# A change to a kernel

A Trainium2 kernel in Tile. Each change is traced through the code before it is run; then its result is given, and at the end why.

## The inputs

From the reference program:

~~~python
D_MODEL = 1024
BATCH = 1
SEQ = 256
DEPTH = 2
MLA_HEADS = 8
MLA_Q_RANK = 512
MLA_KV_RANK = 256
MLA_NOPE = 128
MLA_ROPE = 64
MLA_V = 128
ROPE_THETA = 10000.0
Q_BLOCK = 128
NSA_HEADS = 16
NSA_GROUPS = 4
NSA_DK = 96
NSA_DV = 64
CMP_LEN = 32
CMP_STRIDE = 16
SEL_BLOCK = 64
SEL_TOPN = 16
WINDOW = 512
NSA_Q_BLOCK = 64
N_BRANCH = 3
FORCE = 1e6
REL_BUCKETS = 32
REL_MAX_DIST = 128
D_FF = 2816
N_EXPERTS = 8
TOP_K = 2
D_FF_EXPERT = 3584
MOE_BLOCK = 256
LN_EPS = 1e-5
RMS_EPS = 1e-6
kernel_name = 'hybrid_mla_nsa_deepnorm_moe'
~~~

The reference program's inputs, by name, type and shape:

~~~text
x: float32 [1, 256, 1024]
mla_w_in: float32 [1, 1024, 832]
mla_q_norm: float32 [1, 512]
mla_w_q_up: float32 [1, 512, 1536]
mla_kv_norm: float32 [1, 256]
mla_w_kv_up: float32 [1, 256, 2048]
mla_w_out: float32 [1, 1024, 1024]
nsa_w_in: float32 [1, 1024, 3504]
nsa_cmp_pe_k: float32 [1, 32, 96]
nsa_cmp_w1_k: float32 [1, 32, 96, 96]
nsa_cmp_w2_k: float32 [1, 96, 96]
nsa_cmp_pe_v: float32 [1, 32, 64]
nsa_cmp_w1_v: float32 [1, 32, 64, 64]
nsa_cmp_w2_v: float32 [1, 64, 64]
nsa_w_out: float32 [1, 1024, 1024]
rel_bias: float32 [32, 16]
ffn_w_gate: float32 [1, 1024, 2816]
ffn_w_up: float32 [1, 1024, 2816]
ffn_w_down: float32 [1, 2816, 1024]
moe_w_router: float32 [1, 1024, 8]
moe_w_gate: float32 [1, 8, 1024, 3584]
moe_w_up: float32 [1, 8, 1024, 3584]
moe_w_down: float32 [1, 8, 3584, 1024]
ln_mix_g: float32 [2, 1024]
ln_mix_b: float32 [2, 1024]
ln_ffn_g: float32 [2, 1024]
ln_ffn_b: float32 [2, 1024]
~~~

## The kernel

This version passes the check below. Parts that the changes do not touch are left out, as marked.

~~~python
import math
from collections import deque
from contextlib import ExitStack
import concourse.bass as bass
import concourse.tile as tile
from concourse import mybir
F32 = mybir.dt.float32
F32R = mybir.dt.float32r
I32 = mybir.dt.int32
AF = mybir.ActivationFunctionType
ALU = mybir.AluOpType
AX = mybir.AxisListType
# ... lines 13 to 18 left out
FE = 3584
FF = 2816
NJ = FE // 512
def body(tc, a, out, tap=None, upto=9):
# ... lines 23 to 25 left out
    ctx.enter_context(tc.manual_schedule(engines={mybir.EngineType.PE}))
    man = ctx.enter_context(ExitStack())
    man.enter_context(tc.manual_schedule(engines={mybir.EngineType.DVE, mybir.EngineType.Activation, mybir.EngineType.Pool}))
    cp = ctx.enter_context(tc.tile_pool(name="const", bufs=1))
    st = ctx.enter_context(tc.tile_pool(name="stream", bufs=1))
    xp = ctx.enter_context(tc.tile_pool(name="xs", bufs=1))
# ... lines 32 to 35 left out
    def nm(p):
        uid[0] += 1
        return f"{p}{uid[0]}"
    def f(ap):
        return ap.bitcast(F32)
# ... lines 41 to 47 left out
    def slot(pool_, tag, bufs=1):
        return lambda: pool_.tile([128, 2048], F32, tag=tag, bufs=bufs, name=nm("raw"))
# ... lines 50 to 86 left out
    def split_half(raw, i, own=None, later=False, done=None, n_=None):
# ... lines 88 to 98 left out
        def rest():
            (pool if later == "pool" else dve).tensor_tensor(lo[:, :h], src, f(hi[:, :h]), op=ALU.subtract)
            if done:
                done()
# ... lines 103 to 109 left out
        def w(k, c0=0, c1=None):
            return tuple(t[:, k % (na // 2), c0:nb if c1 is None else c1] for t in parts[k // (na // 2)])
# ... lines 112 to 121 left out
    plan, chunks, halves, ring, nload, last_in = [], {}, deque(), deque(), [0], {}
# ... lines 123 to 130 left out
    def add(key, src, shape, uses, own=None, auto=True, where="raw"):
# ... lines 132 to 140 left out
        chunks[key] = c
        halves.extend([(c, 0), (c, 1)])
    def fetch(c):
        assert all(z.whole[1] for z in c.prev), c.key
        c.raw = load(c.src, c.shape, c.where)
# ... lines 146 to 153 left out
    def pump(n=1, later=False):
        for _ in range(n):
            if not halves:
                return
            c, i = halves[0]
            if c.raw is None or c.blocked:
                return
            if c.own is None:
                if not free:
                    if ring[0][0].uses[ring[0][1]] > 0:
                        return
                    free.append(ring.popleft()[2])
                    if len(free) + len(ring) > ring_n[0]:
                        given.append(free.pop())
                        continue
                n_ = free.popleft()
                ring.append((c, i, n_))
            elif i == 0:
                c.own = c.own()
            halves.popleft()
            def done(c=c, i=i):
                c.whole[i] = True
                loads()
            c.parts[i] = split_half(c.raw, i, c.own, later, done, None if c.own else n_)
# ... lines 178 to 180 left out
        def w(k, c0=0, c1=None):
            i = k // (na // 2)
            while c.parts[i] is None:
                m = len(halves)
                pump()
                assert len(halves) < m, (key, k, halves[0][0].key, ring[0][0].key if ring else None)
            if not c.whole[i]:
                flush()
            c.uses[i] -= 1
            assert c.uses[i] >= 0, key
            return tuple(t[:, k % (na // 2), c0:nb if c1 is None else c1] for t in c.parts[i])
        return w
    ring_n, given = [HL], []
    auto = [True]
    def mm3(o, l, r, first, last):
        lh, ll = l
        rh, rl = r
        pe.matmul(o, lh, rh, start=first, stop=False)
        pe.matmul(o, lh, rl, start=False, stop=False)
        pe.matmul(o, ll, rh, start=False, stop=last)
        if auto[0]:
            pump()
    def sl(pair, *ix):
        return pair[0][ix], pair[1][ix]
    def now(thunks):
        for th in thunks:
            th()
    fq = deque()
    def fill(n):
        for _ in range(min(n, len(fq))):
            fq.popleft()()
    C = cp.tile([128, a["consts"].shape[1]], F32, name="consts")
    sp.dma_start(C[:, 0:128], a["consts"][:, 0:128])
    x0 = xp.tile([128, 2, D], F32, tag="xna", bufs=1, name="x0")
# ... lines 215 to 225 left out
    def own_x():
        return [xp.tile([128, 2048], F32R, tag=z, bufs=1, name=nm("wox")) for z in ("xTh", "xTl")]
# ... lines 228 to 230 left out
        return [xo.tile([128, 2048], F32R, tag="xe", bufs=2, name=nm("woe")) for _ in range(2)]
    def own_m():
        return [ep.tile([128, 2048], F32R, tag=z, bufs=1, name=nm("wom")) for z in ("y", "s2")]
# ... lines 234 to 239 left out
    for kp in range(4):
        add(("mo", kp), *rows(a["mla_w_out"][0], kp), 4, own_x if kp == 1 else None)
    def add_gu(i, own=None):
        for q, w in (("g", wg), ("u", wu)):
            add((q, i), w[:, :, i * 256:(i + 1) * 256], (8, 256), 8, own if q == "g" else None)
    def add_d(i, own=None):
        add(("d", i), *rows(a["ffn_w_down"][0], i), 4, own)
# ... lines 247 to 253 left out
    add(("vs",), wn[:, :, 2560:2816], (8, 256), 8)
    for i in range(2):
        add(("vg", i), wn[:, 4 * i:4 * i + 4, 3200:3504], (4, 304), 4, None if i else own_e)
# ... lines 257 to 259 left out
    cols = [(k, c, c0 + 128 * c) for k, c0, n in cols for c in range(n)]
    for i in range(0, len(cols), 2):
        for j, (k, c, c0) in enumerate(cols[i:i + 2]):
            ctile[k, c] = i // 2, j
        add(("ct", i // 2), [wn[:, :, c0:c0 + 128] for _, _, c0 in cols[i:i + 2]], (16, 128), 8)
    if len(cols) % 2:
        c = plan[-1]
        c.uses[1], c.whole[1] = 0, True
        halves.pop()
    for kp in range(4):
        add(("no", kp), *rows(a["nsa_w_out"][0], kp), 4, own_x if kp == 1 else None,
            where=["xnb", "lng", "raw", "raw"][kp])
    def moe_src(key):
        k, e, j, i = key[:4]
        if k == "md":
            if key[4:]:
# ... lines 276 to 279 left out
        v = a["moe_w_gate" if k == "mg" else "moe_w_up"][0, e].rearrange("(k p) n -> p k n", p=128)
        return v[:, 4 * i:4 * i + 4, j * 512:(j + 1) * 512], (4, 512)
    def moe_keys():
        prev = None
        for e in range(E):
            for j in range(NJ):
                for k in ("mg", "mu"):
                    yield from ((k, e, j, i) for i in range(2))
                if prev:
                    yield from (("md", *prev, i) for i in range(2))
                prev = e, j
        yield from (("md", *prev, i, 1) for i in range(2))
    first = [["four"] * 2] * 4 + ["raw"] * 5 + ["s1", "xe", "xTh", "xTl", "xna", "xe", "s2", "x3Tl", ["whi", "wlo"]]
    then = ["raw"] * 5 + ["s1", "xTh", "xTl", "xna", "s2", "x3Tl", ["whi", "wlo"]]
    keys = list(moe_keys())
    seq = first + then * 4 + (then + ["x3Th"]) * 30
    for n, key in enumerate(keys):
# ... lines 297 to 299 left out
        add(key, *moe_src(key), 4 if n < 4 else 2, own_m if n == 0 else None, auto=n >= len(first), where=where)
# ... lines 301 to 307 left out
    ident = off["ident"]
    trim = off["tri"]
    utri = off["utri"]
    iota = off["iota"]
# ... lines 312 to 322 left out
    def bc_load(g, b, p=None, tag="lng"):
        t = (p or xp).tile([128, 2, D], F32, tag=tag, bufs=1, name=nm("lng"))
# ... lines 325 to 327 left out
    def new_xT():
        return (xp.tile([128, 8, 256], F32R, tag="xTh", bufs=1, name=nm("xTh")),
                xp.tile([128, 8, 256], F32R, tag="xTl", bufs=1, name=nm("xTl")))
    def evac2(hi, lo, src, hv=None):
        act.copy(hi, src)
        dve.tensor_tensor(lo, src, f(hi), op=ALU.subtract)
    def transpose_x(xn, xT, t, kk, bank=None):
        p = (bank or pT)()
        for i in range(4):
            k = 4 * kk + i
            pe.transpose(p[:, i * 128:(i + 1) * 128], xn[:, t, k * 128:(k + 1) * 128], ident)
        evac2(*(z[:, 4 * kk:4 * kk + 4, t * 128:(t + 1) * 128] for z in xT), p.rearrange("p (k n) -> p k n", k=4))
    def rpow(o, i):
        pool.tensor_tensor(o, i, nhalf.to_broadcast(list(i.shape)) if i.shape[-1] > 1 else nhalf, op=ALU.pow)
    H = [slice(0, 512), slice(512, 1024)]
    def ln_sums():
        return xp.tile([128, 16], F32, tag="lnst", bufs=2, name=nm("lnst"))
    def ln_scr():
        return xp.tile([128, 512], F32, tag="lnsc", bufs=1, name=nm("lnsc"))
    def ln_square(sm, r, hf, scr):
        if hf == 0:
            dve.tensor_scalar(sm[:, 2:3], sm[:, 0:1], -2.0 / D, None, op0=ALU.mult)
        act.activation(scr, r[:, H[hf]], AF.Square, bias=sm[:, 2:3], accum_out=sm[:, 3 + hf:4 + hf])
    def ln_mean(sm):
        dve.tensor_scalar(sm[:, 5:6], sm[:, 0:1], sm[:, 1:2], -1.0 / D, op0=ALU.add, op1=ALU.mult)
        act.activation(sm[:, 6:7], sm[:, 5:6], AF.Square, bias=sm[:, 2:3], scale=-1.0)
    def ln_rstd(sm):
        dve.tensor_scalar(sm[:, 7:8], sm[:, 3:4], sm[:, 4:5], 1.0 / D, op0=ALU.add, op1=ALU.mult)
        dve.tensor_scalar(sm[:, 7:8], sm[:, 7:8], sm[:, 6:7], LN_EPS, op0=ALU.subtract, op1=ALU.add)
        rpow(sm[:, 8:9], sm[:, 7:8])
    def ln_gain(sm, r, z, g, hf):
        dve.scalar_tensor_tensor(z[:, H[hf]], r[:, H[hf]], sm[:, 5:6], g[:, H[hf]], op0=ALU.add, op1=ALU.mult)
    def ln_out(sm, z, b, hf):
        dve.scalar_tensor_tensor(z[:, H[hf]], z[:, H[hf]], sm[:, 8:9], b[:, H[hf]], op0=ALU.mult, op1=ALU.add)
    def ln_tile(xr, hsrc, xn, t, g, b):
        r = xn[:, t, :]
        sm = ln_sums()
        def s1():
            scr = ln_scr()
            for i, c in enumerate(H):
                dve.scalar_tensor_tensor(r[:, c], xr[:, t, c], ALPHA, hsrc[i], op0=ALU.mult, op1=ALU.add,
# ... lines 369 to 382 left out
    for kk in range(2):
        for t in range(2):
            transpose_x(x0, xT, t, kk, pT if kk else pA)
        pump(1)
# ... lines 387 to 392 left out
    def latent(j, k):
        o = krp[:64, :256] if j == 6 else lat[j][:, :256]
        mm3(o, get("win", k // 2)(k % 2, j * 128, min(j * 128 + 128, 832)), sl(xT, slice(None), k), k == 0, k == 7)
# ... lines 396 to 398 left out
    pump(2)
    auto[0] = False
    p = pT()
    pe.transpose(p[:, :6], gn, ident[:6, :6])
    dve.tensor_copy(gq, p[:, :6])
    for j in (6, 0, 1, 2, 3, 4, 5):
        for k in (6, 7):
            latent(j, k)
        if j == 6:
            act.copy(krl, krp[:64, :256])
# ... lines 409 to 412 left out
        dve.scalar_tensor_tensor(lT[1][:, j, :], p, gq[:, j:j + 1], f(lT[0][:, j, :]), op0=ALU.mult, op1=ALU.subtract)
        j0 = 4 * (j // 4)
        if j > j0:
            dve.tensor_tensor(sq[:, j0, :], sq[:, j0, :], sq[:, j, :], op=ALU.add)
    pump(3)
# ... lines 418 to 423 left out
    def q_rope(t):
        p = pA()
        for k in range(4):
            mm3(p, sl(lT, slice(None), k, slice(t * 128, t * 128 + 128)), get("qr")(k), k == 0, k == 3)
        pqr.append(p)
    def q_heads(c):
        def go(i2):
            p = pA()
            for i in range(2):
                for k in range(4):
                    mm3(p[:, i * 256:(i + 1) * 256], get("q", c)(k, (2 * i2 + i) * 128, (2 * i2 + i) * 128 + 128),
                        sl(lT, slice(None), k), k == 0, k == 3)
            return p, 4 * c + 2 * i2
        def put(p, h0):
            dve.tensor_tensor(qn[:, h0:h0 + 2, :], p.rearrange("p (i n) -> p i n", i=2),
                              rbc[:, 0, None, :].to_broadcast([128, 2, 256]), op=ALU.mult)
# ... lines 440 to 443 left out
    def rope_k():
# ... lines 445 to 447 left out
        dve.tensor_tensor(tm[:, :, 0, :], krv[:, :, 1, :], nsin, op=ALU.mult)
        dve.tensor_tensor(tm[:, :, 1, :], krv[:, :, 0, :], sin, op=ALU.mult)
        for t in range(2):
            dve.tensor_tensor(kc_[:, t], krv[:, t], cos[:, t, None, :].to_broadcast([128, 2, 32]), op=ALU.mult)
        for c in range(2):
            dve.tensor_tensor(kr2[:, :, c, :], kc_.rearrange("p t h n -> p t (h n)"),
                              tm.rearrange("p t h n -> p t (h n)"), op=ALU.add)
    def rope_kT():
        p = pT()
        for t in range(2):
            pe.transpose(p[:, t * 128:(t + 1) * 128], kr2[:, t].rearrange("p c n -> p (c n)"), ident)
        act.copy(krT, p[:, :256])
    rt = {}
    def rope_q(t):
# ... lines 462 to 465 left out
        dve.tensor_tensor(t1.rearrange("p (h n) -> p h n", h=16), qr[:, t, :].rearrange("p (h n) -> p h n", h=16),
                          cos[:, t, None, :].to_broadcast([128, 16, 32]), op=ALU.mult)
        dve.tensor_tensor(t2v[:, :, 0, :], qv[:, :, 1, :], nsin[:, t, None, :].to_broadcast([128, 8, 32]), op=ALU.mult)
        dve.tensor_tensor(t2v[:, :, 1, :], qv[:, :, 0, :], sin[:, t, None, :].to_broadcast([128, 8, 32]), op=ALU.mult)
        dve.tensor_tensor(t1, t1, t2, op=ALU.add)
        rt[t] = t1
    def rope_qT(t):
        p = pT()
        for c in range(4):
            pe.transpose(p[:, c * 128:(c + 1) * 128], rt[t][:, c * 128:(c + 1) * 128], ident)
        act.copy(qrT[:, :, t * 128:(t + 1) * 128], p.rearrange("p (c n) -> p c n", c=4))
    def kv_heads(c):
        def keys(hp):
            p = pA()
            for i in range(2):
                for k in range(2):
                    mm3(p[:, i * 256:(i + 1) * 256], get("kv", c)(k, (2 * hp + i) * 256, (2 * hp + i) * 256 + 128),
                        sl(lT, slice(None), 4 + k), k == 0, k == 1)
            h0 = 4 * c + 2 * hp
            dve.tensor_tensor(kn[:, h0:h0 + 2, :], p.rearrange("p (i n) -> p i n", i=2),
                              rbc[:, 1, None, :].to_broadcast([128, 2, 256]), op=ALU.mult)
        def vals(t):
            p = pA()
            for k in range(2):
                mm3(p.rearrange("p (i n) -> p i n", i=4), sl(lT, slice(None), 4 + k, slice(t * 128, t * 128 + 128)),
# ... lines 491 to 499 left out
    for q, (n, s2) in enumerate(((512.0, 192.0), (256.0, 1.0))):
        dve.tensor_scalar(rnat[:, q, :], psn[:, 2 * q:2 * q + 2], s2 / n, s2 * RMS_EPS, op0=ALU.mult, op1=ALU.add)
# ... lines 502 to 504 left out
    for t in range(2):
        pe.transpose(p[:, t * 64:(t + 1) * 64], krl[:, t * 128:(t + 1) * 128], ident[:64, :64])
    act.copy(kr, p[:, :128].rearrange("p (t n) -> p t n", t=2))
# ... lines 508 to 513 left out
    for q in range(2):
        for t in range(2):
            dve.tensor_scalar(dg[:, q, t, :], ident, rnat[:, q, t:t + 1], None, op0=ALU.mult)
    go, put = q_heads(0)
    pump(2)
# ... lines 519 to 522 left out
    act.copy(rbc, p.rearrange("p (q n) -> p q n", q=2))
    pq.append(go(1))
# ... lines 525 to 532 left out
    pump(2)
# ... lines 534 to 537 left out
    pump(2)
    g_ln, b_ln = bc_load(a["ln_mix_g"][0], a["ln_mix_b"][0])
    oT = tuple(xo.tile([128, 8, 256], F32R, tag="xe", bufs=2, name=nm("oT")) for _ in range(2))
    x1 = xp.tile([128, 2, D], F32, tag="xnb", bufs=1, name="x1")
    aS = {}
    BL = ((0, 0, 128), (1, 128, 256))
    def att_s(h0):
        ps = [pB(), pB()]
        for t, c0, nk in BL:
            for i, p in enumerate(ps):
                pe.matmul(p[:, c0:c0 + nk], qn[:, h0 + i, t * 128:t * 128 + 128], kn[:, h0 + i, :nk], start=True, stop=False)
            for i, p in enumerate(ps):
                c = slice(64 * i, 64 * i + 64)
                pe.matmul(p[:, c0:c0 + nk], qrT[c, h0 // 2, t * 128:t * 128 + 128], krT[c, :nk], start=False, stop=True)
        for i, p in enumerate(ps):
            sm_ = mp.tile([128, 384], F32, tag="s", bufs=3, name=nm("s"))
            nmx = mp.tile([128, 4], F32, tag="nmx", bufs=3, name=nm("nmx"))
            for t, c0, nk in BL:
                dve.tensor_tensor_reduce(sm_[:, c0:c0 + nk], p[:, c0:c0 + nk], trim[:, 256 - nk:], -1.0, 3e38,
                                         ALU.add, ALU.min, nmx[:, t:t + 1])
                act.activation(sm_[:, c0:c0 + nk], sm_[:, c0:c0 + nk], AF.Exp, bias=nmx[:, t:t + 1], scale=-1.0,
                               accum_out=nmx[:, 2 + t:3 + t])
            aS[h0 + i] = sm_, nmx
    def att_d(h):
# ... lines 562 to 564 left out
        for t, c0, nk in BL:
            dve.tensor_scalar(sm_[:, c0:c0 + nk], sm_[:, c0:c0 + nk], nmx[:, t:t + 1], None, op0=ALU.mult)
    def att_t(h):
        sm_, _ = aS.pop(h)
        p = pT()
        for b in range(3):
            pe.transpose(p[:, b * 128:(b + 1) * 128], sm_[:, b * 128:(b + 1) * 128], ident)
        pt_ = mp.tile([128, 384], F32, tag="pt", bufs=2, name=nm("ptT"))
        act.copy(pt_, p[:, :384])
        aS[h, 1] = pt_
    def att_v(h):
# ... lines 576 to 579 left out
        evac2(oT[0][:, h, :], oT[1][:, h, :], p[:, :256])
    def accum(acc, t, w, lhs, kp, nk, kks=(0, 1)):
        if acc[t] is None:
            acc[t] = [pA(), pA()]
        for kk in kks:
            k = 2 * kp + kk
            for hf in range(2):
                mm3(acc[t][hf], lhs(k, t * 128, t * 128 + 128), w(kk, hf * 512, hf * 512 + 512), k == 0, k == nk - 1)
    acc = [None, None]
    def cut(pair):
        return lambda k, c0, c1: (pair[0][:, k, c0:c1], pair[1][:, k, c0:c1])
    def wo(t, kp, kks=(0, 1)):
        accum(acc, t, get("mo", kp), cut(oT), kp, 8, kks)
    chunks["mo", 1].blocked = False
# ... lines 594 to 599 left out
    for h in range(8):
# ... lines 601 to 605 left out
        pump(2)
# ... lines 607 to 618 left out
    fp = fl.enter_context(tc.tile_pool(name="ffn", bufs=1))
    chunks["g", 0].blocked = chunks["g", 1].blocked = False
    wo(1, 1, (1,))
    pump(2)
    wo(0, 3)
    L = [ln_tile(x0, acc[t], x1, t, g_ln, b_ln) for t in range(2)]
    now(L[0])
    wo(1, 2)
    pump(2, 'pool')
# ... lines 628 to 641 left out
    pump(1)
    now(L[1][2:])
    pump(1)
# ... lines 645 to 648 left out
    def nat(q, i, t, ks=range(8)):
        if (i, t) not in pn:
            pn[i, t] = pB() if i == 0 else pA()
        c0 = 256 * (q == "u")
        for k in ks:
            mm3(pn[i, t][:, c0:c0 + 256], sl(xT, slice(None), k, slice(t * 128, t * 128 + 128)), get(q, i)(k),
                k == 0, k == 7)
    hn = {}
    def nat_h(i, t):
        p = pn.pop((i, t))
        sg = fp.tile([128, 256], F32, tag="sg", bufs=2, name=nm("sg"))
        hn[i, t] = fp.tile([128, 256], F32, tag="hh0", bufs=4, name=nm("hh"))
        act.activation(sg, p[:, :256], AF.Silu)
        dve.tensor_tensor(hn[i, t], sg, p[:, 256:], op=ALU.mult)
    def nat_T(i):
        hT = h_tiles()
        for t in range(2):
            p = pT()
            for c in range(2):
                pe.transpose(p[:, c * 128:(c + 1) * 128], hn[i, t][:, c * 128:(c + 1) * 128], ident)
            evac2(*(z[:, :, t * 128:(t + 1) * 128] for z in hT), p[:, :256].rearrange("p (c n) -> p c n", c=2))
        return hT
# ... lines 671 to 679 left out
    auto[0] = True
# ... lines 681 to 695 left out
    def ffn_gu(i):
        hT = h_tiles()
        pp = [(pT if i % 2 else pB)() for _ in range(2)]
        for q in range(2):
            for c in range(2):
                for k in range(8):
                    mm3(pp[c][:, q * 256:(q + 1) * 256], get("gu"[q], i)(k, c * 128, c * 128 + 128),
                        sl(xT, slice(None), k), k == 0, k == 7)
        for c in range(2):
            p = pp[c]
            sg = fp.tile([128, 256], F32, tag="sg", bufs=2, name=nm("sg"))
            hh = fp.tile([128, 256], F32, tag="hh", bufs=2, name=nm("hh"))
            act.activation(sg, p[:, :256], AF.Silu)
            dve.tensor_tensor(hh, sg, p[:, 256:], op=ALU.mult)
            evac2(hT[0][:, c, :], hT[1][:, c, :], hh)
        return hT
    acc = [None, None]
    hTs = {}
    def dn(t, i):
        accum(acc, t, get("d", i), lambda k, c0, c1: tuple(z[:, k % 2, c0:c1] for z in hTs[i]), i, FF // 128)
    hTs[0] = nat_T(0)
    for i in range(2, NP):
        if i == NP - 1:
            chunks["d", NP - 3].blocked = chunks["d", NP - 2].blocked = False
            chunks["vg", 0].blocked = False
# ... lines 721 to 723 left out
        if i == 4:
            p = pT()
            pe.matmul(p[:16, :384], rb, ohb, start=True, stop=True)
            act.copy(bv, p[:16, :384])
# ... lines 728 to 731 left out
    x2 = xp.tile([128, 2, D], F32, tag="xna", bufs=1, name="x2")
    auto[0] = False
    dn(0, NP - 2)
    dn(0, NP - 1)
    pump(5)
    L = [ln_tile(x1, acc[t], x2, t, g_ln, b_ln) for t in range(2)]
# ... lines 738 to 741 left out
    def dn_last(kk):
        accum(acc, 1, get("d", NP - 1), lambda k, c0, c1: tuple(z[:, k % 2, c0:c1] for z in hTs[NP - 1]), NP - 1,
              FF // 128, (kk,))
    dn_last(0)
    pump(1)
# ... lines 747 to 757 left out
    tp = ctx.enter_context(tc.tile_pool(name="four", bufs=1))
    def four(dt=F32):
        return tp.tile([128, 1024], dt, tag="four", bufs=4, name=nm("four"))
# ... lines 761 to 766 left out
    def ev(dst, src, scale=None):
        alt[0] ^= 1
        if alt[0]:
            act.activation(dst, src, AF.Copy, scale=1.0 if scale is None else scale)
        elif scale is None:
            dve.tensor_copy(dst, src)
        else:
            dve.tensor_scalar(dst, src, scale, None, op0=ALU.mult)
    def t_tile(key, c, p, ks=range(8)):
        i, j = ctile[key, c]
        for k in ks:
            mm3(p, get("ct", i)(8 * j + k), sl(xT, slice(None), k), k == 0, k == 7)
    def heads_T(key, put, scale=None, eng=None):
        S = {}
        def go(c, q):
# ... lines 782 to 784 left out
            t_tile(key, c, p[:, :256], (2 * q, 2 * q + 1))
            b = 0
            while q == 3 and b < 128:
                h, ro = divmod(c * 128 + b, 96)
                n_ = min(96 - ro, 128 - b, {0: 128, 32: 32, 64: 64, 96: 32}[b], {0: 128, 32: 32, 64: 64}[ro])
                if eng is act or eng is None and c != 1:
# ... lines 791 to 795 left out
    def nat_part(S, t, w, n, ks):
        if t not in S:
            S[t] = pA()
        for k in ks:
            mm3(S[t][:, :n], sl(xT, slice(None), k, slice(t * 128, t * 128 + 128)), w(k), k == 0, k == 7)
    def put_vg(t, p):
        ev(vsw[:, t, 1, :], p[:, :256])
        act.activation(ig[:, t, :], p[:, 256:304], AF.Exp, scale=-1.0)
        dve.tensor_scalar(ig[:, t, :], ig[:, t, :], 1.0, None, op0=ALU.add)
# ... lines 805 to 818 left out
    auto[0] = True
# ... lines 820 to 834 left out
    wr = xp.tile([128, 512], F32, tag="lnsc", bufs=1, name="wr")[:, :64].rearrange("p (k e) -> p k e", k=8)
    pool.dma_start(wr, a["moe_w_router"][0].rearrange("(k p) e -> p k e", p=128))
    act.copy(wrs[:, :, 0:8], wr)
# ... lines 838 to 844 left out
    pe.transpose(p[:96, :32], pe_n[:, :96], ident[:32, :32])
    pe.transpose(p[:64, 32:64], pe_n[:, 96:], ident[:32, :32])
    act.copy(pek, p[:96, :32])
    act.copy(pev, p[:64, 32:64])
    w1k = [four()[:96, :768].rearrange("p (l e) -> p l e", l=8) for _ in range(4)]
# ... lines 850 to 860 left out
    hv = xp.tile([128, 512], F32, tag="lnsc", bufs=1, name="hv")[:64].rearrange("p (g i n) -> p g i n", g=4, i=4)
    pool.memset(hv, 0.0)
    pool.memset(kcmpT, 0.0)
    def cmp_x(srcT, pe_t, dd, nc_):
        nl_ = 32 // nc_
        X = ce.tile([128, nl_, 4, 15], F32, name=nm("X"))
        for c in range(nc_):
            for g in range(4):
                base = srcT[:, g, :]
                win = bass.AP(tensor=base.tensor, offset=base.offset + c, ap=[base.ap[0], [nc_, nl_], [16, 15]])
                dve.tensor_tensor(X[c * dd:(c + 1) * dd, :, g, :], win,
                                  pe_t[:, c::nc_, None].to_broadcast([dd, nl_, 15]), op=ALU.add)
        return X
    def cmp_hidden(X, w1, dd, nc_, dst):
# ... lines 875 to 882 left out
        act.copy(h, p[:dd, :60])
        dve.tensor_tensor(u, h, h, op=ALU.mult)
        dve.tensor_scalar(u, u, 0.044715, 1.0, op0=ALU.mult, op1=ALU.add)
        dve.tensor_tensor(u, u, h, op=ALU.mult)
        act.activation(u, u, AF.Exp, scale=-2.0 * math.sqrt(2.0 / math.pi))
        dve.tensor_scalar(u, u, 1.0, None, op0=ALU.add)
        dve.reciprocal(u, u)
        hv3, uv3 = (z.rearrange("p (g n) -> p g n", g=4) for z in (h, u))
        dve.tensor_tensor(dst, hv3, uv3, op=ALU.mult)
# ... lines 892 to 897 left out
    qg, th = q_group(0)
    now(th)
# ... lines 900 to 908 left out
    act.copy(kcmpT[:, :, :15], p[:96, :60].rearrange("p (g n) -> p g n", g=4))
    T = [four().rearrange("p (h n) -> p h n", h=4) for _ in range(4)]
# ... lines 911 to 925 left out
    def cmp_s(g):
# ... lines 927 to 930 left out
        for t in range(2):
            pv = p[:, 64 * t:64 * t + 64].rearrange("p (h n) -> p h n", h=4)
            nv, j0 = (15, 31) if t else (7, 159)
            dve.tensor_tensor(s[:, t, :, :nv], pv[:, :, :nv], T[g][:, :, j0:j0 + 16 * (nv - 1) + 1:16],
                              op=ALU.add)
# ... lines 936 to 941 left out
    def cmp_d(g):
# ... lines 943 to 946 left out
        for t in range(2):
            dve.tensor_tensor(s[:, t], s[:, t], cmask[:, t, None, :].to_broadcast([128, 4, 16]), op=ALU.mult)
        dve.tensor_reduce(m0, s8, axis=AX.X, op=ALU.add)
        dve.scalar_tensor_tensor(m[:, 0], m[:, 0], 1e-30, igv[:, :, 4 * g:4 * g + 4, 0], op0=ALU.max, op1=ALU.mult)
        dve.reciprocal(m1, m0)
        dve.tensor_tensor(pc.rearrange("p t h n -> p (t h) n")[:, :, :16], s8,
                          m1[:, :, None].to_broadcast([128, 8, 16]), op=ALU.mult)
    def cmp_t(g):
        p = pT()
        for t in range(2):
            pe.transpose(p[:, t * 128:(t + 1) * 128], pc[:, t].rearrange("p h n -> p (h n)"), ident)
        aC[g] = lp.tile([128, 256], F32, tag="pcT", bufs=2, name=nm("pcT"))
        act.copy(aC[g], p[:, :256])
    th = heads_T("kw", lambda h: kswT[:, h, 1, :])
    now(th[:4])
    cmp_mm(0, qg, 0)
    cmp_mm(0, qg, 1)
    now(th[4:6])
# ... lines 965 to 967 left out
    now(th[6:9])
    cmp_d(0)
    now(th[9:])
# ... lines 971 to 973 left out
    for i in range(4):
        act.copy(vcmp[32 * i:32 * i + 32, :, i, :], p[32 * i:32 * i + 32, :256].rearrange("p (g n) -> p g n", g=4))
# ... lines 976 to 978 left out
    def nsa_s(g, i, t, qT):
# ... lines 980 to 984 left out
        m = lp.tile([128, 4], F32, tag="nm", bufs=4, name=nm("nm"))
        for b in range(2):
            c = slice(b * nk, (b + 1) * nk)
            dve.tensor_tensor_reduce(s[:, c], p[:, c], T[g][:, i, 256 - nk:], -1.0, 3e38, ALU.add, ALU.min, m[:, b:b + 1])
            act.activation(s[:, c], s[:, c], AF.Exp, bias=m[:, b:b + 1], scale=-1.0, accum_out=m[:, 2 + b:3 + b])
        return s, m
    def nsa_d(g, i, t, sm):
        s, m = sm
        h, nk = 4 * g + i, 128 * (t + 1)
        dve.scalar_tensor_tensor(m[:, 0:2], m[:, 2:4], 1e-30, igv[:, t, h, 1:3], op0=ALU.max, op1=ALU.mult)
        dve.reciprocal(m[:, 2:4], m[:, 0:2])
        for b in range(2):
            c = slice(b * nk, (b + 1) * nk)
            dve.tensor_scalar(s[:, c], s[:, c], m[:, 2 + b:3 + b], None, op0=ALU.mult)
    def nsa_t(t, sm, eng):
# ... lines 1000 to 1002 left out
        for b in range(nb):
            pe.transpose(p[:, b * 128:(b + 1) * 128], s[:, b * 128:(b + 1) * 128], ident)
        sT = lp.tile([128, 512], F32, tag="sT", bufs=4, name=nm("sT"))
        (dve.tensor_copy if eng is dve else act.copy)(sT[:, :nb * 128], p[:, :nb * 128])
        return sT
    O, late = {}, []
    def nsa_v(g, i, t, sTs):
# ... lines 1010 to 1020 left out
        if i == 3:
            late.append((g, t))
    def nsa_o(g, t):
        k0 = 2 * (g % 2)
        evac2(*(z[:, k0:k0 + 2, t * 128:(t + 1) * 128] for z in oT[g // 2]),
              O.pop((g, t))[:, :256].rearrange("p (c n) -> p c n", c=2))
    def xe_tile():
        return xo.tile([128, 2048], F32R, tag="xe", bufs=2, name=nm("xe"))
    oT = []
    for _ in range(2):
        x = xe_tile()
        oT.append(tuple(z.rearrange("p (c n) -> p c n", c=4) for z in (x[:, :1024], x[:, 1024:])))
    acc = [None, None]
    def wo(t, kp, kks=(0, 1)):
        accum(acc, t, get("no", kp), lambda k, c0, c1: tuple(z[:, k % 4, c0:c1] for z in oT[k // 4]), kp, 8, kks)
    steps = [(g, 2 * c + q, t) for g in range(4) for c in range(2) for t in range(2) for q in range(2)]
    aS, aT = {}, {}
    LS, LT = 2, 4
    NS = len(steps)
    auto[0] = False
    for n in range(NS + LT):
        if n < NS:
            g, i, t = steps[n]
            if n % 8 == 0:
                if g > 0:
                    qg = qn_
                if g < 3:
                    qn_, th = q_group(g + 1)
                    fq.extend(th)
                else:
                    chunks["no", 1].blocked = False
                    fq.extend([lambda t=t, kp=kp, kk=kk: wo(t, kp, (kk,)) for t, kp in ((0, 0), (0, 1), (0, 2))
                               for kk in range(2)])
            aS[n] = nsa_s(g, i, t, qg)
        if 0 <= n - 1 < NS:
            nsa_d(*steps[n - 1], aS[n - 1])
        if n in (0, 1, 5, 8, 11, 15, 16, 18, 19, 20, 21, 23, 24, 25, 26, 27, 28, 30, 31, 32, 33, 34, 35):
            pump(1, True)
        if n == 28:
            g_ln, b_ln = bc_load(a["ln_mix_g"][1], a["ln_mix_b"][1])
        fill((2, 2, 1, 1, 3, 1, 2, 0, 2, 2, 1, 1, 3, 1, 2, 0, 2, 2, 1, 1, 3, 1, 2, 0, 1, 1, 1, 1, 0, 1, 1, 2, 1, 1, 1, 1, 1)[n])
# ... lines 1062 to 1070 left out
        if 0 <= n - LS < NS:
            aT[n - LS] = nsa_t(steps[n - LS][2], aS.pop(n - LS), dve if n in (1, 2, 4, 9, 10, 12, 17, 18, 20, 25, 26, 28, 33, 34, 36) else act)
        while late:
            nsa_o(*late.pop(0))
        if 0 <= n - LT < NS and (n - LT) % 2:
            nsa_v(*steps[n - LT], [aT.pop(n - LT - 1), aT.pop(n - LT)])
        flush()
    fill(99)
# ... lines 1079 to 1081 left out
    pump(2)
# ... lines 1083 to 1086 left out
    ep = el.enter_context(tc.tile_pool(name="moe", bufs=1))
    def pre(q, j, i):
        fetch(chunks["m" + q, 0, j, i])
    def wmoe(*key):
        if any(chunks[key].uses):
            return get(*key)
        return wload(*moe_src(key))
# ... lines 1094 to 1100 left out
    chunks["mg", 0, 0, 0].blocked = False
    pump(1)
    pump(1, "pool")
    pump(1, True)
    wo(0, 3)
    pre("u", 0, 0)
    x3 = xp.tile([128, 2, D], F32, tag="xnb", bufs=1, name="x3")
    x3T = (ep.tile([128, 8, 256], F32R, tag="x3Th", name="x3Th"), ep.tile([128, 8, 256], F32R, tag="x3Tl", name="x3Tl"))
    lg = ep.tile([128, 2, 8], F32, name="lg")
    lgT = ep.tile([16, 256], F32, name="lgT")
    two = ep.tile([16, 8], F32, name="two")
    dve.tensor_tensor(two, ident[:16, 0:8], ident[:16, 8:16], op=ALU.add)
    sel = ep.tile([128, 2, 8], F32, name="sel")
    coef = ep.tile([128, 2, 8], F32, name="coef")
    cs = ep.tile([128, 2, 2], F32, name="cs")
    cmp = [ep.tile([128, 2, 8, 8], F32, name=nm("cmp")) for _ in range(2)]
    posm = ep.tile([128, 2, 8], F32, name="posm")
    L = [ln_tile(x2, acc[t], x3, t, g_ln, b_ln) for t in range(2)]
# ... lines 1119 to 1125 left out
    pump(1, "pool")
# ... lines 1127 to 1131 left out
    pump(1, "pool")
# ... lines 1133 to 1139 left out
        ctx.close()
        return
    def logits():
        p = pT()
        q = p[:16, :256]
        pe.matmul(q, wrs[:, 0, :], x3T[0][:, 0, :], start=True, stop=False)
        for k in range(8):
            pe.matmul(p[:8, :256], wrs[:, k, 0:8], x3T[1][:, k, :], start=False, stop=False)
        for k in range(1, 8):
            pe.matmul(q, wrs[:, k, :], x3T[0][:, k, :], start=False, stop=k == 7)
        act.copy(lgT, q)
    def logits_T():
        p = pT()
        for t in range(2):
            pe.matmul(p[:, t * 8:t * 8 + 8], lgT[:, t * 128:t * 128 + 128], two, start=True, stop=True)
        dve.tensor_copy(lg, p[:, :16].rearrange("p (t e) -> p t e", t=2))
    def choose():
        lj = lg[:, :, None, :].to_broadcast([128, 2, 8, 8])
        le = lg[:, :, :, None].to_broadcast([128, 2, 8, 8])
        c0, c1 = cmp
        dve.tensor_tensor(c0, lj, le, op=ALU.is_equal)
        dve.tensor_tensor(c0, c0, jlt[:, None].to_broadcast([128, 2, 8, 8]), op=ALU.mult)
        dve.tensor_tensor(c1, lj, le, op=ALU.is_gt)
        dve.tensor_tensor(c0, c0, c1, op=ALU.add)
        dve.tensor_reduce(sel, c0, axis=AX.X, op=ALU.add)
        dve.tensor_scalar(sel, sel, 1.5, None, op0=ALU.is_lt)
        dve.tensor_reduce(cs[:, 0], lg, axis=AX.X, op=ALU.max)
        dve.tensor_tensor(coef, lg, cs[:, 0, :, None].to_broadcast([128, 2, 8]), op=ALU.subtract)
        act.activation(coef, coef, AF.Exp)
    def weigh():
        dve.tensor_tensor(coef, coef, sel, op=ALU.mult)
        dve.tensor_reduce(cs[:, 0], coef, axis=AX.X, op=ALU.add)
        dve.reciprocal(cs[:, 1], cs[:, 0])
        dve.tensor_tensor(coef, coef, cs[:, 1, :, None].to_broadcast([128, 2, 8]), op=ALU.mult)
# ... lines 1174 to 1179 stand in the diff
        pe.matmul(p[:, 0:8], utri, sel[:, 0, :], start=True, stop=True)
        pe.matmul(p[:, 8:16], utri, sel[:, 1, :], start=True, stop=False)
        pe.matmul(p[:, 8:16], ones, sel[:, 0, :], start=False, stop=True)
        pe.matmul(p[:, 16:24], ones, sel[:, 0, :], start=True, stop=False)
        pe.matmul(p[:, 16:24], ones, sel[:, 1, :], start=False, stop=True)
        dve.scalar_tensor_tensor(posm, p[:, :16].rearrange("p (t e) -> p t e", t=2), 1.0, sel, op0=ALU.add, op1=ALU.mult)
        dve.tensor_scalar(posm, posm, -1.0, None, op0=ALU.add)
# ... lines 1187 to 1206 stand in the diff
                S["p"] = pT()
            p = S["p"]
            for i in range(i0, i0 + 2):
                k = 4 * kk + i
                for t in range(2):
# ... lines 1212 to 1218 stand in the diff
                pe.transpose(p[:, t * 128:(t + 1) * 128], f(G["oh"][:, t, :]), ident)
            act.copy(G["ohT"], p[:, :256].rearrange("p (t n) -> p t n", t=2))
        return G, [onehot] + [lambda kk=kk, i0=i0: tokens(kk, i0) for kk in range(2) for i0 in (0, 2)] + [onehot_T]
    def hid(pg, pu):
        sh = four()
        sg, hh = sh[:, :512], sh[:, 512:]
        act.activation(sg, pg, AF.Silu)
# ... lines 1226 to 1240 stand in the diff
            for t in range(2):
# ... lines 1242 to 1250 stand in the diff
    def dense_u(t, kh):
        dense(pu[t], t, get("mu", 0, 0, kh), kh)
    hds = []
    def hidden(t):
        hh = hid(pg[t], pu[t])
        hd = four(F32R)
        hds.append((hd[:, :512], hd[:, 512:]))
        evac2(*hds[t], hh)
    if not tap:
        L[1][0]()
    dense_g(0, 0)
    if not tap:
        now(L[1][1:])
    pump(1)
    dense_g(0, 1)
    transpose_x(x3, x3T, 1, 0)
    transpose_x(x3, x3T, 1, 1)
    pump(1)
    pre("u", 2, 1)
    pre("d", 1, 0)
    g_ln, b_ln = bc_load(a["ln_ffn_g"][1], a["ln_ffn_b"][1])
    dense_u(0, 0)
    logits()
    dense_g(1, 0)
    y = ep.tile([128, 2, D], F32, tag="y", name="y")
    pre("d", 1, 1)
    pump(1)
    logits_T()
    choose()
    dense_g(1, 1)
    pump(1)
    slots()
    weigh()
    G0, th = gather(0, 0)
    th[0]()
    dense_u(0, 1)
    scale(0)
    hidden(0)
    scale(1)
    dense_u(1, 0)
    pump(1)
    dense_u(1, 1)
    hidden(1)
    pre("g", 3, 0)
    now(th[1:5])
    pump(1)
    hT0 = hid_G(G0)
    pump(1)
    ring_n[0] -= 1
    th[5]()
    pump(1)
# ... lines 1302 to 1332 stand in the diff
        evac2(*oo, acc[hf])
        return oo
    def scatter(e, oo, ohT, hf, t, sums=None):
        c = slice(hf * 512, hf * 512 + 512)
        p = pT()
        pe.matmul(p, ohT[:, t, :], oo[hf][0], start=True, stop=False)
# ... lines 1339 to 1386 stand in the diff
            for t in range(2):
                scatter(e, oo, G["ohT"], hf, t)
    sums = [ln_sums() for _ in range(2)]
    def n_square(t, hf, scr):
        ln_square(sums[t], y[:, t, :], hf, scr)
    def n_gain(t, hf, z):
        ln_gain(sums[t], y[:, t, :], z[:, t, :], g_ln, hf)
    def n_out(t, hf, z):
        ln_out(sums[t], z[:, t, :], b_ln, hf)
        sp.dma_start(out[0, t * 128:(t + 1) * 128, H[hf]], z[:, t, H[hf]])
    def norm_rest(z):
        n_gain(0, 1, z)
        ln_rstd(sums[0])
        ln_mean(sums[1])
        n_gain(1, 0, z)
        for i in range(2):
            n_out(0, i, z)
        ln_rstd(sums[1])
        n_gain(1, 1, z)
        for i in range(2):
            n_out(1, i, z)
    def norm_tiles():
        return ln_scr(), xp.tile([128, 2, D], F32, tag="xna", bufs=1, name=nm("z"))
    def end(dn, ev_, sc):
        scr, z = norm_tiles()
        dn(0)
        ev_(0)
        fq.extend([lambda: None, lambda: (sc(0, 0, sums), n_square(0, 0, scr)), lambda: sc(0, 1, sums)])
        dn(1)
        ev_(1)
        n_square(1, 0, scr)
        sc(1, 0, sums)
        n_square(0, 1, scr)
        sc(1, 1, sums)
        ln_mean(sums[0])
# ... lines 1422 to 1427 stand in the diff
    man.close()
    free.clear()
    free.extend(z for z in range(HL) if z not in given)
    vmax = nc.values_load(cnti[0:1, 8:9], min_val=0, max_val=256)
    with tc.If(vmax > 128):
        for e in range(E):
            with tc.If(nc.values_load(cnti[0:1, e:e + 1], min_val=0, max_val=256) > 128):
                G, th = gather(e, 128)
                now(th)
                run([(e, 128)], G, None)
        scr, z = norm_tiles()
        for t in range(2):
            for hf in range(2):
                dve.tensor_reduce(sums[t][:, hf:hf + 1], y[:, t, H[hf]], axis=AX.X, op=ALU.add)
                n_square(t, hf, scr)
        ln_mean(sums[0])
        n_gain(0, 0, z)
        norm_rest(z)
    el.close()
    ctx.close()
CONST_COLS = [("ident", 128), ("tri", 256), ("utri", 128), ("iota", 256), ("jlt", 64), ("cmask", 32),
              ("cos", 64), ("sin", 64), ("nsin", 64)]
def constants():
    import numpy as np
    c = {}
    i = np.arange(128)
    c["ident"] = np.eye(128)
    c["tri"] = np.concatenate([np.zeros((128, 128)), np.where(i[None, :] > i[:, None], NEG, 0.0)], 1)
    c["utri"] = (i[:, None] < i[None, :]).astype(np.float64)
    c["iota"] = np.tile(np.arange(256.0), (128, 1))
    e = np.arange(8)
    c["jlt"] = np.tile((e[None, :] < e[:, None]).astype(np.float64).reshape(1, 64), (128, 1))
    n = np.arange(16)
# ... lines 1461 to 1475 left out
    oh = np.zeros((33, 384), np.float32)
    oh[np.where(dist < 0, 32, bk), idx] = 1.0
    return {"consts": np.ascontiguousarray(packed), "bucket": oh}
# ... lines 1479 to 1499 left out
~~~

## The check

Each version is built for the chip and then run in the instruction-level simulator with its race detector on. The run must end, and the outputs must be finite and agree with the reference within bounds. A version can fail by a data race, a semaphore race, a deadlock, NaN or inf, wrong values, a read of memory that it has not written, or a refusal by the build. The simulator fills memory that was never written with NaN and refuses most reads of bytes that still belong to an earlier tile. Tile gives a tile its slot at its first write; tiles of one tag take their slots in the order in which the code first writes them, while other ready work may be reordered; a deadlock over slots is found when the kernel is built.

## Change 1, to the kernel above

~~~diff
--- before.py
+++ after.py
@@ -1174,6 +1174,15 @@
     def scale(t):
         act.activation(y[:, t, :], x3[:, t, :], AF.Copy, scale=ALPHA)
     cnt = ep.tile([128, 10], F32, name="cnt")
+    fold = ep.tile([128, 8], F32, name="fold")
+    upper = ep.tile([128, 128], F32, name="upper")
+    dve.tensor_scalar(upper, iota[:, :128], 64.0, -64.0, op0=ALU.is_ge, op1=ALU.mult)
+    twice = ep.tile([128, 128], F32, name="twice")
+    pool.memset(twice, 0.0)
+    for i in range(2):
+        act.copy(twice[0:64, 64 * i:64 * i + 64], ident[0:64, 0:64])
+    shift = ep.tile([128, 64], F32R, name="shift")
+    act.copy(shift, ident[:, 64:128])
     cnti = ep.tile([1, 9], I32, name="cnti")
     def slots():
         p = pT()
@@ -1187,20 +1196,25 @@
         dve.tensor_copy(cnt[:, 0:8], p[:, 16:24])
         dve.tensor_reduce(cnt[:, 8:9], cnt[:, 0:8], axis=AX.X, op=ALU.max)
         dve.tensor_copy(cnti, cnt[0:1, 0:9])
+        dve.tensor_scalar(fold, cnt[:, 0:8], 64.5, None, op0=ALU.is_lt)
     def dense(p, t, w, kh):
         for k in range(4):
             kk = 4 * kh + k
             mm3(p, sl(x3T, slice(None), kk, slice(t * 128, t * 128 + 128)), w(k), kk == 0, kk == 7)
     def gather(e, base):
-        G = {}
+        G = {"n": None}
         def onehot():
             oh = ep.tile([128, 2, 128], F32R, tag="oh", bufs=2, name=nm("oh"))
             ohT = ep.tile([128, 2, 128], F32R, tag="ohT", bufs=2, name=nm("ohT"))
+            slot_of = iota[:, base:base + 128]
+            if base == 0:
+                slot_of = ep.tile([128, 128], F32, tag="slot", bufs=1, name=nm("slot"))
+                dve.scalar_tensor_tensor(slot_of, upper, fold[:, e:e + 1], iota[:, :128], op0=ALU.mult, op1=ALU.add)
             for t in range(2):
-                dve.tensor_scalar(oh[:, t, :], iota[:, base:base + 128], posm[:, t, e:e + 1], None, op0=ALU.is_equal)
+                dve.tensor_scalar(oh[:, t, :], slot_of, posm[:, t, e:e + 1], None, op0=ALU.is_equal)
             G["oh"], G["ohT"] = oh, ohT
             x = ep.tile([128, 2048], F32R, tag="x3Th", bufs=1, name=nm("xe")) if (e, base) == (0, 0) else xe_tile()
-            G["xe"] = x[:, :1024].rearrange("p (k n) -> p k n", k=8), x[:, 1024:].rearrange("p (k n) -> p k n", k=8)
+            G["xe"] = x.rearrange("p (k n) -> p k n", k=8)
         S = {}
         def tokens(kk, i0):
             if i0 == 0:
@@ -1212,7 +1226,7 @@
                     pe.matmul(p[:, i * 128:(i + 1) * 128], x3[:, t, k * 128:(k + 1) * 128], f(G["oh"][:, t, :]),
                               start=t == 0, stop=t == 1)
             if i0:
-                evac2(*(z[:, 4 * kk:4 * kk + 4, :] for z in G["xe"]), p.rearrange("p (k n) -> p k n", k=4))
+                evac2(*(G["xe"][:, 4 * kk:4 * kk + 4, q:q + 128] for q in (0, 128)), p.rearrange("p (k n) -> p k n", k=4))
         def onehot_T():
             p = pT()
             for t in range(2):
@@ -1226,15 +1240,24 @@
         dve.tensor_tensor(hh, sg, pu, op=ALU.mult)
         return hh
     def hT_tiles():
-        hT = four(F32R)
-        return hT[:, :512], hT[:, 512:]
-    def hid_T(hh):
+        return four(F32R).rearrange("p (c n) -> p c n", c=4)
+    def hT_evac(p):
+        hT = hT_tiles()
+        evac2(hT[:, :, :128], hT[:, :, 128:], p.rearrange("p (c n) -> p c n", c=4))
+        return hT
+    def hid_T(hh, n):
         p = pT()
-        for c in range(4):
-            pe.transpose(p[:, c * 128:(c + 1) * 128], hh[:, c * 128:(c + 1) * 128], ident)
-        hT = hT_tiles()
-        evac2(hT[0], hT[1], p)
-        return hT
+        def each(m, w):
+            for c in range(4):
+                m(p[:, c * 128:(c + 1) * 128], hh[:, c * 128:(c + 1) * 128], w)
+        if n is None:
+            each(pe.transpose, ident)
+        else:
+            with tc.If(n > 64) as big:
+                each(pe.transpose, ident)
+            with big.Else():
+                each(lambda *z: pe.matmul(*z, start=True, stop=True), twice)
+        return hT_evac(p)
     def hid_G(G):
         p = pT()
         for c in range(4):
@@ -1242,9 +1265,7 @@
                 for q in range(2):
                     pe.matmul(p[:, c * 128:(c + 1) * 128], hds[t][q][:, c * 128:(c + 1) * 128], G["oh"][:, t, :],
                               start=t == 0 and q == 0, stop=t == 1 and q == 1)
-        hT = hT_tiles()
-        evac2(hT[0], hT[1], p)
-        return hT
+        return hT_evac(p)
     pg, pu = [pA(), pA()], [pA(), pA()]
     def dense_g(t, kh):
         dense(pg[t], t, get("mg", 0, 0, kh), kh)
@@ -1302,31 +1323,75 @@
     pre("g", 3, 1)
     loads()
     auto[0] = True
-    def half_ffn(which, e, j, xe, hold=False):
+    counts = nc.values_load_multi_w_load_instructions(cnti[0:1, 0:8], engines=[mybir.EngineType.PE], min_val=0,
+                                                      max_val=256)[1]
+    low = xp.tile([128, 512], F32R, tag="lnsc", bufs=1, name="low")
+    pool.memset(f(low[0:64]), 0.0)
+    def kept(key, d):
+        if key in chunks:
+            chunks[key].uses = [u + d for u in chunks[key].uses]
+    def passes(n, steps):
+        def three():
+            for o, x, (rh, rl), first, last in steps:
+                mm(o, x[:, 0:128], rh, first, False)
+                mm(o, x[:, 0:128], rl, False, False)
+                mm(o, x[:, 128:256], rh, False, last)
+        def two():
+            for o, x, (rh, rl), first, last in steps:
+                mm(o, x[:, 64:192], rh, first, False)
+                mm(o[:64], x[:, 0:64], rl, False, last)
+        if n is None:
+            three()
+            return
+        with tc.If(n > 64) as big:
+            three()
+        with big.Else():
+            two()
+    def mm(o, l, r, first, last):
+        pe.matmul(o, l, r, start=first, stop=last, skip_group_check=True)
+    def rest(n=4):
+        if auto[0]:
+            pump(n)
+    def half_ffn(which, e, j, G, hold=False, mid=None):
         p = pA()
+        n = G["n"]
         for kh in range(2):
+            if kh and mid:
+                mid()
             w = wmoe(which, e, j, kh)
-            for k in range(4):
-                kk = 4 * kh + k
-                if hold and kk == 3:
-                    auto[0] = False
-                mm3(p, sl(xe, slice(None), kk), w(k), kk == 0, kk == 7)
-                if kk % 2:
-                    fill(1)
+            kept((which, e, j, kh), 1)
+            ws = [w(k) for k in range(4)]
+            passes(n, [(p, G["xe"][:, 4 * kh + k, :], ws[k],
+                        kh == 0 and k == 0, kh == 1 and k == 3) for k in range(4)])
+            kept((which, e, j, kh), -1)
+            if hold:
+                auto[0] = False
+            rest()
+            fill(2)
+        if n is not None:
+            act.copy(low[64:128], p[64:128])
         return p
-    def down(e, j, hT, acc, i):
+    def whole(p, n):
+        if n is not None:
+            with tc.If(n < 65):
+                mm(p[:64], shift, low, False, True)
+    def down(e, j, hT, acc, i, n):
         tail = (e, j) == (E - 1, NJ - 1)
-        w = wmoe("md", e, j, i, *[1] * tail)
+        key = ("md", e, j, i, *[1] * tail)
+        w = wmoe(*key)
         if tail:
-            for c in range(4):
-                mm3(acc[i], sl(hT, slice(None), slice(c * 128, c * 128 + 128)), w(c), False, c == 3)
-                fill(1)
+            for c0 in (0, 2):
+                kept(key, 1)
+                passes(n, [(acc[i], hT[:, c, :], w(c), False, c == 3) for c in (c0, c0 + 1)])
+                kept(key, -1)
+                fill(2)
             return
-        for kk in range(2):
-            c = 2 * i + kk
-            for hf in range(2):
-                mm3(acc[hf], sl(hT, slice(None), slice(c * 128, c * 128 + 128)),
-                    w(kk, hf * 512, hf * 512 + 512), j == 0 and c == 0, j == NJ - 1 and c == 3)
+        kept(key, 1)
+        passes(n, [(acc[hf], hT[:, 2 * i + kk, :], w(kk, hf * 512, hf * 512 + 512),
+                    j == 0 and i == 0 and kk == 0, j == NJ - 1 and i == 1 and kk == 1)
+                   for kk in range(2) for hf in range(2)])
+        kept(key, -1)
+        rest()
     def outs(acc, hf):
         oo = four(F32R)
         oo = oo[:, :512], oo[:, 512:]
@@ -1339,48 +1404,52 @@
         pe.matmul(p, ohT[:, t, :], oo[hf][1], start=False, stop=True)
         dve.scalar_tensor_tensor(y[:, t, c], p, coef[:, t, e:e + 1], y[:, t, c], op0=ALU.mult, op1=ALU.add,
                                  accum_out=sums[t][:, hf:hf + 1] if sums is not None else None)
-    def run(passes, G, prev, end=None):
+    def run(todo, G, prev, end=None):
         pend = None
-        for n, (e, base) in enumerate(passes):
+        for n, (e, base) in enumerate(todo):
             nxt = None
             for j in range(NJ):
                 if prev is not None and prev[:2] == (e, j):
                     continue
-                pg = half_ffn("mg", e, j, G["xe"])
+                pg = half_ffn("mg", e, j, G)
                 if prev is not None:
                     phT = prev[3]()
                 if j == 1 and n > 0:
                     fq.extend([lambda hf=hf, t=t, a=pend: scatter(*a, hf, t) for hf in range(2) for t in range(2)])
-                if j == 3 and n + 1 < len(passes):
-                    nxt, th = gather(*passes[n + 1])
+                if j == 3 and n + 1 < len(todo):
+                    nxt, th = gather(*todo[n + 1])
+                    nxt["n"] = counts[todo[n + 1][0]]
                     th[0]()
                 if j == NJ - 2 and nxt is not None:
                     fq.extend(th[1:])
-                last = n == len(passes) - 1 and j == NJ - 1
-                pu = half_ffn("mu", e, j, G["xe"], last)
-                hh = hid(pg, pu)
+                last = n == len(todo) - 1 and j == NJ - 1
+                pu = half_ffn("mu", e, j, G, last, lambda: whole(pg, G["n"]))
                 auto[0] = bool(halves)
                 if prev is not None:
                     pe_, pj, pG = prev[:3]
                     if pj == 0:
                         acc = [pB(), pB()]
-                    down(pe_, pj, phT, acc, 0)
+                    down(pe_, pj, phT, acc, 0, pG["n"])
                     fill(99)
+                    whole(pu, G["n"])
+                    hh = hid(pg, pu)
                     if last:
-                        hT = hid_T(hh)
-                    down(pe_, pj, phT, acc, 1)
+                        hT = hid_T(hh, G["n"])
+                    down(pe_, pj, phT, acc, 1, pG["n"])
                     if pj == NJ - 1:
                         pend = (pe_, [outs(acc, hf) for hf in range(2)], pG["ohT"])
-                prev = (e, j, G, lambda hh=hh: hid_T(hh))
+                else:
+                    hh = hid(pg, pu)
+                prev = (e, j, G, lambda hh=hh, n=G["n"]: hid_T(hh, n))
             if nxt is not None:
                 G = nxt
         oo = []
         if end is not None:
-            end(lambda hf: down(e, NJ - 1, hT, acc, hf), lambda hf: oo.append(outs(acc, hf)),
+            end(lambda hf: down(e, NJ - 1, hT, acc, hf, G["n"]), lambda hf: oo.append(outs(acc, hf)),
                 lambda hf, t, sums: scatter(e, oo, G["ohT"], hf, t, sums))
             return
         for i in range(2):
-            down(e, NJ - 1, hT, acc, i)
+            down(e, NJ - 1, hT, acc, i, G["n"])
         for hf in range(2):
             oo.append(outs(acc, hf))
         for hf in range(2):
@@ -1422,6 +1491,7 @@
         n_square(1, 1, scr)
         n_gain(0, 0, z)
         norm_rest(z)
+    G0["n"] = counts[0]
     run([(e, 0) for e in range(E)], G0, (0, 0, G0, lambda: hT0), end)
     auto[0] = False
     assert not halves and all(c.uses == [0, 0] for c in plan)
~~~

### Trace

1. Hunks in order.
- H1: new `ep` tiles `fold` [128,8], `upper` [128,128], `twice` [128,128], `shift` [128,64] F32R. VectorE writes `upper`, GpSimd memsets `twice`, ScalarE copies into `twice` and `shift`.
- H2: `fold` written in `slots`. `G["n"]` added, tile tag "slot" added, `G["xe"]` becomes one [128,8,256] view.
- H3: `tokens` evacuates hi to columns 0:128 and lo to 128:256.
- H4, H5: `hT` becomes [128,4,256]. `hid_T` branches on `n`. `hid_G` uses `hT_evac`.
- H6: `counts` in TensorE registers, `low` on tag "lnsc" (bufs 1) with a memset. New `passes`, `mm`, `rest`, `kept`, `whole`. `half_ffn` and `down` rewritten.
- H7: `run` reordered: `hid` after `down(...,0)` and `whole(pu)`.
- H8: `G0["n"] = counts[0]`.

2. One-hot. `upper` is -64 on columns 64..127 and 0 below. With `fold` = 1 (count ≤ 64), `slot_of` is column mod 64, so slot s appears at columns s and s+64. With `fold` = 0 it is `iota`. `slots()` writes `fold` before `gather(0, 0)` and `th[0]()`. The thresholds `is_lt 64.5`, `n > 64` and `n < 65` agree on integers. All inputs start at partition 0.

3. `two()` for gate and up. `x[:, 0:128]` is [hi|hi] and `x[:, 128:256]` is [lo|lo]. `x[:, 64:192]` is therefore [hi|lo]: rows 0:64 get hi·rh and rows 64:128 get lo·rh. `mm(o[:64], x[:, 0:64], rl, ...)` adds hi·rl to rows 0:64. Only kh=0, k=0 carries `start`, over all 128 partitions. `whole` computes `shift.T @ low`, and `shift` = `ident[:, 64:128]` picks `low[64+m]`. Rows 0:64 then hold all three terms. The Trainium skill, PSUM — Partial Sum Buffer, states that `last_mm` leaves the written-bits set, so this `start=False` matmul adds.

4. Does anything overwrite `low` before it is used? Per trip: ScalarE copy (pg), `whole(pg)` through `mid` at kh=1 of "mu", ScalarE copy (pu), `whole(pu)`. Each copy is traced after the read of the previous value. Partitions 0:64 come from `pool.memset(f(low[0:64]), 0.0)`, so 0·0 is added, not NaN. The memset writes an F32R tile through an F32 view and an F32R matmul reads it; the Trainium skill does not say whether the build accepts that. Partition 64 is a quadrant start, and ScalarE may read PSUM. `whole` writes the bank that the copy read, and the data edge through `low` orders the two.

5. Hidden rows 64:128 in the folded case hold silu(lo·rh)·(lo·rh), finite. `twice` is zero on those rows and has the identity twice on rows 0:64, so `p` = [hh^T | hh^T]. Each of the four matmuls has `start=True, stop=True` and nothing accumulates. For (0,0), `hid_G` takes the duplicated `oh` and gives the same shape.

6. `down`, folded. Rows 0:64 of `acc` get hi·rh + hi·rl and rows 64:128 get lo·rh. `ohT` has a token at rows s and s+64, so `scatter` sums both. Trip j=0, i=0, kk=0 starts each of the two banks once; j=6, i=1, kk=1 stops them. In the tail, c = 0..3 with `False` start continues `acc[i]`.

7. `uses` and the ring. `kept(+1)`, four `w` calls, `kept(-1)` give the old net count, so the final assert holds on counts. For "mg" uses are 2+1 per half and fall to 1, then 0. The +1 stops a pump inside `w(2)` from freeing half 0 before `passes` is traced. All `w` calls are evaluated outside the `If`, so no pump or flush is traced inside it. Can `w(2)` stall on its assert? Only if `ring[0]` is half 0 of the same chunk, which needs a ring of one slot. `HL` is left out. `rest()` pumps 4 times where `mm3` pumped 4 times. In the final block all uses are 0, `wmoe` goes to `wload`, and `kept` nets to zero before the next `any(...)`.

8. Tag "four" (bufs 4), steady trip. `phT` (A), `outs` pair when pj = 6 (B, C), `sh` (D). Trip j=0: A, D, then B, C: four live. Trip j=1: `phT` needs a slot while `hh` (D) is live; A was released after `down(...,1)`. Then `sh` needs one: the scatters queued at j == 1 run through `fill(2)` twice in "mu" and free B and C first. On the last trip `phT`, `sh`, `hT` are live, then two `outs`; `phT` and `sh` are released by then. The tag suffices.

9. Tag "lnsc" (bufs 1): does `low` free the slot in time? Earlier holders (`scr` of `L[1]`) end before `low`. The next tile is `scr` in `end`: `scr, z = norm_tiles()`. Its first write is `n_square(0, 0, scr)`, queued into `fq` after `dn(0)`. The last access to `low` is `whole(pu, G["n"])` on trip (7,6), traced before `end`. The read sits inside an `If`, but the release follows the block and precedes `scr`. In the final block `G["n"]` is None: `half_ffn` skips the copy, `whole` does nothing, `hid_T` transposes. `low` is not touched after `scr`, so no slot cycle forms.

10. PSUM. `pg` and `pu` now live until after `down(...,0)`. Two `pA` tiles per trip, where four were live at `pg, pu = [pA(), pA()], [pA(), pA()]`. The next `pg` takes a third. In `hid_T` the first write to `p` lies inside both arms of an `If` while the tile is made outside. The same holds for `p` in `half_ffn` and `acc`. The slot is given at first write; the Trainium skill does not say how a first write in two arms is placed. Both arms write all 128 partitions and all 512 columns, so the reads after the block find written bytes on either path.

11. Neighbours and control. Each `If` holds TensorE matmuls only, and `counts` is loaded for PE alone. `cnti` is written in `slots()` before the load. The conditions on one `n` are exclusive and consistent. Matmuls of 64 columns and 128 rows use one row tile, so no row-tile bank conflict arises. The Trainium skill, TensorE: Matmul & The Clock Gate, states that matmuls start and end in program order. On VectorE the new two-input instruction has `upper`, `iota`, `fold` from partition 0. The last `hid_T(hh)` lambda in `prev` is never called, as before.

12. Space. Per partition: `fold` 32, `upper` 512, `twice` 512, `shift` 256, "slot" 512 bytes, 1824 in all. The pool totals are left out, so no sum can be formed.

13. Weighing. Values close in both arms (steps 3, 5, 6), slots close (8, 9), and every new read has a writer. Open points are unseen: SBUF headroom, first writes inside `If` arms, the F32-view memset of `low`. None is shown to fail by the printed lines. The riskiest new access is `mm(p[:64], shift, low, False, True)`, closed by the memset of `low[0:64]` and `act.copy(low[64:128], p[64:128])`. The forecast is a pass, with a build refusal the next most likely.

Verdict before the run: it passes the check (chance of passing: 62 in 100).

### Result

The version passed the check. It also gave the right result on a Trainium2 chip.

## Why change 1 passed

A near version deadlocked:

~~~text
DeadlockException: Deadlock detected!
Tile raw869_5710 (needed by I-5711, InstDMACopy from kernel.py::78) is waiting for a slot of tag 's1' of pool 'moe' (bufs=1); all of that tag's slots are held by raw777_5078.
Tile raw815_5332 (needed by I-5333, InstDMACopy from kernel.py::78) is waiting for a slot of tag 's2' of pool 'moe' (bufs=1); all of that tag's slots are held by wom779_5081.
Tile lnsc804_5221 (needed by I-5224, InstActivation from kernel.py::350) is waiting for a slot of tag 'lnsc' of pool 'xs' (bufs=1); all of that tag's slots are held by low_5214.
[cut]
~~~

From that version to this one:

~~~diff
--- before.py
+++ after.py
@@ -1184,6 +1184,4 @@
     shift = ep.tile([128, 64], F32R, name="shift")
     act.copy(shift, ident[:, 64:128])
-    low = xp.tile([128, 512], F32R, tag="lnsc", bufs=1, name="low")
-    pool.memset(f(low[0:64]), 0.0)
     cnti = ep.tile([1, 9], I32, name="cnti")
     def slots():
@@ -1328,4 +1326,9 @@
     counts = nc.values_load_multi_w_load_instructions(cnti[0:1, 0:8], engines=[mybir.EngineType.PE], min_val=0,
                                                       max_val=256)[1]
+    low = xp.tile([128, 512], F32R, tag="lnsc", bufs=1, name="low")
+    pool.memset(f(low[0:64]), 0.0)
+    def kept(key, d):
+        if key in chunks:
+            chunks[key].uses = [u + d for u in chunks[key].uses]
     def passes(n, steps):
         def three():
@@ -1357,7 +1360,9 @@
                 mid()
             w = wmoe(which, e, j, kh)
+            kept((which, e, j, kh), 1)
             ws = [w(k) for k in range(4)]
             passes(n, [(p, G["xe"][:, 4 * kh + k, :], ws[k],
                         kh == 0 and k == 0, kh == 1 and k == 3) for k in range(4)])
+            kept((which, e, j, kh), -1)
             if hold:
                 auto[0] = False
@@ -1373,13 +1378,18 @@
     def down(e, j, hT, acc, i, n):
         tail = (e, j) == (E - 1, NJ - 1)
-        w = wmoe("md", e, j, i, *[1] * tail)
+        key = ("md", e, j, i, *[1] * tail)
+        w = wmoe(*key)
         if tail:
             for c0 in (0, 2):
+                kept(key, 1)
                 passes(n, [(acc[i], hT[:, c, :], w(c), False, c == 3) for c in (c0, c0 + 1)])
+                kept(key, -1)
                 fill(2)
             return
+        kept(key, 1)
         passes(n, [(acc[hf], hT[:, 2 * i + kk, :], w(kk, hf * 512, hf * 512 + 512),
                     j == 0 and i == 0 and kk == 0, j == NJ - 1 and i == 1 and kk == 1)
                    for kk in range(2) for hf in range(2)])
+        kept(key, -1)
         rest()
     def outs(acc, hf):
~~~

The tightest place is `low`, which takes the single slot of tag "lnsc" (`bufs=1`) at its memset and keeps it until `whole(pu, G["n"])` on the last trip. The deciding rule is Tile's: a slot is given at the first write, and tiles of one tag are first written in code order. The message shows this rule at work.

In the near version the memset stood before `cnti`, ahead of `L[1][0]()`, whose `s1` calls `scr = ln_scr()`. The message has lnsc804_5221, needed by an InstActivation, waiting on "lnsc" held by low_5214. That activation is the Square into `scr` in `ln_square`, likely for `L[1]`. `low` is freed only in the last trip of the expert loop. The loop needs `x3[:, 1]`, and `x3[:, 1]` needs that `scr`, so the cycle closes. The waits on 's1' and 's2' are likely downstream of it.

Here `low` is created after `counts`, past `now(L[1][1:])`. The next holder, `scr` of `norm_tiles()` in `end`, is first written after the last `whole`. In the final block `G["n"]` is None, so `low` is untouched there. The message does not point to `kept`, and a version with only the move was not run. The chip run gave the right result; which `If` arms it took is not shown.

The trace in hindsight. The forecast was right. Step 9 decided it: `scr` of `L[1]` precedes `low`, and the last `whole` precedes `scr` of `end`.

Step 7 has two false statements. "Only if `ring[0]` is half 0": `pump` also returns on `c.raw is None or c.blocked`. "pumps 4 times where `mm3` pumped 4 times": on the `hold` trip at kh=0 the old code pumped 3 times and the new code pumps 0. Step 8 also counts one tile too many on trip j=0: `down(...,1)`, the last reader of A, is traced before `outs` writes B and C, so three are live there, not four; the tag suffices all the same.

Steps 7, 10 and 12 rested on left-out lines (`HL`, `pA`, pool totals), and "takes a third" was a guess. The result settles SBUF space, first writes inside `If` arms and the F32-view memset.

To carry over. When a new long-lived tile borrows a `bufs=1` tag, list every other tile of that tag in the order of first writes, including those made by deferred thunks. Check that none falls between the new tile's first write and its last read.
